# A change to a kernel

A Trainium2 kernel in Tile for eight cores. Each change is traced through the code before it is run; then its result is given, and at the end why.

## The inputs

From the reference program:

~~~python
D_MODEL = 1024
BATCH = 1
SEQ = 256
DEPTH = 2
CHUNK = 64
CONV_CH = 512
CONV_K = 31
RET_HEADS = 4
RET_DK = 64
RET_DV = 128
RET_QK_W = RET_HEADS * RET_DK
RET_V_W = RET_HEADS * RET_DV
MIX_W = CONV_CH + RET_V_W
IN_W = 2 * CONV_CH + 2 * RET_QK_W + 2 * RET_V_W
ROPE_BASE = 10000.0
D_FF = 3584
N_EXPERTS = 8
TOP_K = 2
MOE_BLOCK = 256
N_DENSE = (DEPTH + 1) // 2
N_MOE = DEPTH // 2
ALPHA = (2.0 * DEPTH) ** 0.25
BETA = (8.0 * DEPTH) ** -0.25
LN_EPS = 1e-5
kernel_name = 'hybrid_conv_retention_moe_block'
_drawn_inputs = setup_float32
def setup_float32(seed: int = 0) -> dict:
    key = jax.random.key(0)
    ks = jax.random.split(key, 20)
    def nrm(k, shape, scale):
        return jax.random.normal(k, shape, jnp.float32) * scale
    return {
        'x': nrm(ks[0], (BATCH, SEQ, D_MODEL), 1.0),
        'w_in': nrm(ks[1], (DEPTH, D_MODEL, IN_W), D_MODEL ** -0.5),
        'w_out': nrm(ks[2], (DEPTH, MIX_W, D_MODEL), BETA * MIX_W ** -0.5),
        'conv_w': nrm(ks[3], (DEPTH, CONV_K, CONV_CH), CONV_K ** -0.5),
        'conv_b': nrm(ks[4], (DEPTH, CONV_CH), 0.02),
        'conv_ln_g': 1.0 + nrm(ks[5], (DEPTH, CONV_CH), 0.02),
        'conv_ln_b': nrm(ks[6], (DEPTH, CONV_CH), 0.02),
        'ret_gn_g': 1.0 + nrm(ks[7], (DEPTH, RET_V_W), 0.02),
        'ln1_g': 1.0 + nrm(ks[8], (DEPTH, D_MODEL), 0.02),
        'ln1_b': nrm(ks[9], (DEPTH, D_MODEL), 0.02),
        'ln2_g': 1.0 + nrm(ks[10], (DEPTH, D_MODEL), 0.02),
        'ln2_b': nrm(ks[11], (DEPTH, D_MODEL), 0.02),
        'dense_w1': nrm(ks[12], (N_DENSE, D_MODEL, D_FF), D_MODEL ** -0.5),
        'dense_w3': nrm(ks[13], (N_DENSE, D_MODEL, D_FF), D_MODEL ** -0.5),
        'dense_w2': nrm(ks[14], (N_DENSE, D_FF, D_MODEL), BETA * D_FF ** -0.5),
        'moe_router': nrm(ks[15], (N_MOE, D_MODEL, N_EXPERTS), D_MODEL ** -0.5),
        'moe_w1': nrm(ks[16], (N_MOE, N_EXPERTS, D_MODEL, D_FF), D_MODEL ** -0.5),
        'moe_w3': nrm(ks[17], (N_MOE, N_EXPERTS, D_MODEL, D_FF), D_MODEL ** -0.5),
        'moe_w2': nrm(ks[18], (N_MOE, N_EXPERTS, D_FF, D_MODEL), BETA * D_FF ** -0.5),
    }
def setup_float32(seed=0):
    import zlib
    import numpy as np
    out = dict(_drawn_inputs(seed))
    spreads = {}
    factors = {'conv_b': 3.884, 'conv_ln_g': 4.613, 'conv_ln_b': 5.503, 'ret_gn_g': 6.316}
    for name, (base, spread) in spreads.items():
        noise = np.random.default_rng([zlib.crc32(name.encode()), seed]).standard_normal(out[name].shape)
        drawn = base * np.exp(spread * noise) if base else spread * noise
        out[name] = __import__('jax').numpy.asarray(drawn.astype(out[name].dtype))
    for name, factor in factors.items():
        out[name] = (out[name] * factor).astype(out[name].dtype)
    return out
def setup_inputs():
    return {k: jnp.asarray(v).astype(jnp.bfloat16) for k, v in setup_float32(0).items()}
~~~

## The kernel

This version passes the check below. Parts that the changes do not touch are left out, as marked.

~~~python
import numpy as np
import ml_dtypes
import concourse.bass as bass
from concourse import mybir
BF = mybir.dt.bfloat16
F32 = mybir.dt.float32
I32 = mybir.dt.int32
ACT = mybir.ActivationFunctionType
# ... lines 9 to 14 stand in the diff
FH = 1792
NF = 14
CAP = 256
BIG = 1000.0
def input_shard_spec():
    return {
# ... lines 21 to 24 left out
        "dense_w1": (None, None, A8),
        "dense_w3": (None, None, A8),
        "dense_w2": (None, A8, None),
        "moe_w1": (None, ("core_a", "core_b"), None, "hbm"),
        "moe_w3": (None, ("core_a", "core_b"), None, "hbm"),
        "moe_w2": (None, ("core_a", "core_b"), "hbm", None),
    }
def _tables():
# ... lines 33 to 53 left out
    lc[64:, 64:] = 1.0 / 128
    tri = (p[:, None] < p[None, :]).astype(np.float64)
    ones = np.ones((128, 128))
    sel4 = np.zeros((128, 128))
# ... lines 58 to 64 stand in the diff
def kernel(tc, ins, outs):
    nc = tc.nc
    out = outs[0]
    pid = nc.partition_id()
# ... lines 69 to 71 left out
    cb_d = nc.inline_tensor(cb_np, name="cst_bf")
    cf_d = nc.inline_tensor(cf_np, name="cst_fp")
    x = ins["x"]
    from contextlib import ExitStack
    with ExitStack() as es:
# ... lines 77 to 101 stand in the diff
        OFF_WO = OFF_A
        OFF_D1 = OFF_WO + 24576
        OFF_D3 = OFF_D1 + 7168
        OFF_D2 = OFF_D3 + 7168
# ... lines 106 to 118 stand in the diff
        VB = cst.tile([128, 2, 4], BF, name="VB")
        nc.gpsimd.memset(VB[:], 0.0)
        BT = cst.tile([128, 2, 8], BF, name="BT")
        nc.gpsimd.memset(BT[:], 0.0)
        with nc.allow_non_contiguous_dma(reason="small per-channel vectors"):
            cw = ins["conv_w"]
# ... lines 125 to 129 left out
            for two in range(2):
                nc.gpsimd.dma_start(out=VB[two * 64:two * 64 + 64, :, 0:1], in_=ins["conv_b"].rearrange("l (c o) -> c l o", o=1))
            nc.gpsimd.dma_start(out=VB[0:64, :, 1:2], in_=ins["conv_ln_g"].rearrange("l (c o) -> c l o", o=1))
            nc.gpsimd.dma_start(out=VB[64:128, :, 1:2], in_=ins["ret_gn_g"].rearrange("l (c o) -> c l o", o=1))
            for l in range(2):
                nc.gpsimd.dma_start(out=BT[0:64, l, :], in_=ins["conv_ln_b"][l].rearrange("(r p) -> p r", p=64))
        LNV = wk.tile([4, 4, 2, 256], BF, name="LNV", tag="k4", bufs=3)
        for i, n in enumerate(("ln1_g", "ln1_b", "ln2_g", "ln2_b")):
            nc.scalar.dma_start(out=LNV[:, i], in_=ins[n].rearrange("l (q f) -> q l f", q=4))
        xr = wk.tile([128, 256], BF, name="xr", tag="hk", bufs=6)
        xs = x[0, bass.ds(pid * 32, 32), :]
        for q in range(4):
            nc.scalar.dma_start(out=xr[q * 32:(q + 1) * 32, :], in_=xs[:, q * 256:(q + 1) * 256])
        def load_wout(l):
# ... lines 144 to 161 stand in the diff
        for e in range(2):
            for w, nm in enumerate(("moe_w1", "moe_w3")):
                tiles = []
                for c in range(2):
# ... lines 166 to 183 stand in the diff
        MHALF = cst.tile([128, 1], F32, name="MHALF")
        nc.gpsimd.memset(MHALF[:], -0.5)
        EPST = cst.tile([128, 1], F32, name="EPST")
        nc.gpsimd.memset(EPST[:], EPS)
        VF = cst.tile([128, 2, 4], F32, name="VF")
        nc.gpsimd.tensor_copy(out=VF[:], in_=VB[:])
        for l in range(2):
            nc.gpsimd.tensor_copy(out=SBs[l][0:64, :, 1, :],
                                  in_=VB[0:64, l, 1:2].unsqueeze(2).to_broadcast([64, 8, 32]))
        def swap_qk(l, eng):
            W = WIN[l]
            for half in range(2):
                dst = W[:, :, 256:384].rearrange("p k (a h f) -> p k a h f", a=2, h=2)[:, :, :, half, :]
                srcv = W[:, :, 128:256].rearrange("p k (a h f) -> p k a h f", a=2, h=2)[:, :, :, 1 - half, :]
                eng.tensor_copy(out=dst, in_=srcv)
        def make_dg(l):
            D = cst.tile([128, 16, 64], BF, name=f"DG{l}", tag="DG")
            nc.gpsimd.tensor_tensor(out=D[:], in0=IDD.unsqueeze(1).to_broadcast([128, 16, 64]),
                                    in1=WT[:, l, :].unsqueeze(2).to_broadcast([128, 16, 64]), op=ALU.mult)
            return D
        DG = [make_dg(0), None]
        swap_qk(0, nc.vector)
        swap_qk(1, nc.gpsimd)
        XT0 = wk.tile([128, 8, 256], BF, name="XT0", tag="k4", bufs=3)
        for a in range(2):
            p_ = pt((128, 8, 128), BF)
            for k in range(8):
# ... lines 211 to 245 stand in the diff
                nc.tensor.transpose(p_[:, j, :], hb[:, j * 128:(j + 1) * 128], IDENT)
            hts = wk.tile([128, 256], BF, tag="hk", name="hts", bufs=6)
            nc.vector.tensor_copy(out=hts[:], in_=p_[:].rearrange("p j c -> p (j c)"))
            HT = wk.tile([128, 8, 2, 4, 32], BF, tag="k4", name=name, bufs=3)
            exchange(HT[:].rearrange("p r j q t -> p r (j q t)"), hts[:], repeat="R p f -> S p R f")
            return lambda k: HT[:, :, k % 2, k // 2, :]
        res = wk.tile([128, 256], F32, name="res0", tag="hres", bufs=2)
        nc.vector.tensor_copy(out=res[:], in_=xr[:])
        def mixer(l, rhs_of, res):
            W = WIN[l]
            SB = SBs[l]
# ... lines 257 to 270 stand in the diff
            nc.vector.tensor_tensor(out=m2[:], in0=pqs[:, 0:256], in1=CS[:, 256:512], op=ALU.mult)
            Q = wk.tile([64, 256], BF, tag="hk", name="Q", bufs=6)
# ... lines 273 to 312 stand in the diff
            z, A = Z[:, :, 0, :], Z[:, :, 1, :]
            zq = wk.tile([128, 8, 32], BF, tag="hk", name="zq", bufs=6)
            nc.vector.tensor_tensor(out=zq[:], in0=z, in1=z, op=ALU.mult)
            pst = pt((128, 2, 4, 32))
            for w, src in ((0, z), (1, zq[:])):
                for R in range(8):
                    nc.tensor.matmul(pst[0:64, w], LC[:, 0:64], src[:, R, :].unsqueeze(1).to_broadcast([128, 4, 32]),
                                     start=(R == 0), stop=(R == 7), skip_group_check=True)
                for h in range(4):
                    for r2 in range(2):
                        nc.tensor.matmul(pst[64:128, w, h, :], LC[:, 64:128], src[:, 2 * h + r2, :],
                                         start=(r2 == 0), stop=(r2 == 1), skip_group_check=True)
            msq = wk.tile([128, 128], F32, tag="hk", name="msq", bufs=6)
            mean = pst[:, 0].rearrange("p h t -> p (h t)")
            e2 = pst[:, 1].rearrange("p h t -> p (h t)")
            nc.scalar.activation(out=msq[:], in_=mean, func=ACT.Square)
            zc = wk.tile([128, 4, 2, 32], F32, tag="w1", name="zc", bufs=4)
            nc.vector.tensor_tensor(out=zc[:], in0=z.rearrange("p (h two) t -> p h two t", two=2),
# ... lines 331 to 371 stand in the diff
            M = 128 if m < 3 else 64
            pa = pt((128, 2, 256))
            for w, D in ((0, D1), (1, D3)):
                for k in range(8):
                    nc.tensor.matmul(pa[0:M, w, :], D[:, k, m * 128:m * 128 + M], rhs1(k), start=(k == 0), stop=(k == 7),
                                     skip_group_check=True)
# ... lines 378 to 384 stand in the diff
                k = k2 * 2 + kk
                for m in range(4):
                    M = 128 if m < 3 else 64
# ... lines 388 to 408 stand in the diff
            off = OFF_D1 if e == 0 else OFF_W13
            for f in range(7):
                T = big.tile([128, 2, 1024], BF, name=f"w2_{e}{f}", offset=off)
# ... lines 412 to 420 stand in the diff
            for q in range(4):
# ... lines 422 to 427 stand in the diff
        nc.gpsimd.tensor_copy(out=RF[:], in_=RT[:])
        p_ = pt((128, 2, 128))
        for j in range(2):
            nc.tensor.transpose(p_[:, j, :], h3[:, j * 128:(j + 1) * 128], IDF[:])
        h3T = wk.tile([128, 2, 128], F32, name="h3T", tag="w1", bufs=4)
        nc.scalar.copy(out=h3T[:], in_=p_[:])
        plg = pt()
# ... lines 435 to 442 left out
        nc.vector.tensor_scalar(out=bs[:], in0=M8[:, 0:1], scalar1=M8[:, 1:2], scalar2=-0.5, op0=ALU.add, op1=ALU.mult)
# ... lines 444 to 449 left out
        for d in range(2):
            nc.vector.scalar_tensor_tensor(out=GS[:, :, d, :], in0=v4(tg), scalar=1.0, in1=v4(mk), op0=ALU.add, op1=ALU.mult)
        GT = wk.tile([128, 2, 2], F32, name="GT")
        exchange(GT[:], GS[:].rearrange("p j d e -> p (j d e)"), rearrange="R (a b) (S e) -> S (R b) a e", sizes={"a": 2, "S": 8})
        mb = wk.tile([128, 2, 2], BF, name="mb")
        nc.vector.tensor_scalar(out=mb[:], in0=GT[:], scalar1=0.0, scalar2=None, op0=ALU.is_gt)
        pp = pt()
        nc.tensor.matmul(pp[:, 0:4], TRI, mb[:].rearrange("p a e -> p (a e)"), start=True, stop=False, skip_group_check=True)
        nc.tensor.matmul(pp[:, 2:4], ONES, mb[:, 0, :], start=False, stop=True, skip_group_check=True)
        nc.tensor.matmul(pp[:, 8:10], ONES, mb[:, 0, :], start=True, stop=False, skip_group_check=True)
        nc.tensor.matmul(pp[:, 8:10], ONES, mb[:, 1, :], start=False, stop=True, skip_group_check=True)
        pos = wk.tile([128, 2, 2], F32, name="pos")
        nc.vector.scalar_tensor_tensor(out=pos[:].rearrange("p a e -> p (a e)"), in0=mb[:].rearrange("p a e -> p (a e)"),
                                       scalar=-BIG, in1=pp[:, 0:4], op0=ALU.mult, op1=ALU.add)
        CN = wk.tile([128, 4], F32, name="CN")
        nc.vector.tensor_scalar(out=CN[:, 0:2], in0=pp[:, 8:10], scalar1=8.0, scalar2=256.0, op0=ALU.max, op1=ALU.min)
        nc.vector.tensor_scalar(out=CN[:, 2:4], in0=pp[:, 8:10], scalar1=128.0, scalar2=255.0, op0=ALU.is_gt, op1=ALU.mult)
# ... lines 467 to 472 stand in the diff
            for a in range(2):
                nc.vector.tensor_scalar(out=S[e][:, a, :], in0=IOTA, scalar1=pos[:, a, e:e + 1], scalar2=None, op0=ALU.is_equal)
        for e in range(2):
            for a in range(2):
                nc.vector.tensor_scalar(out=SG[e][:, a, :], in0=IOTA, scalar1=pos[:, a, e:e + 1], scalar2=GT[:, a, e:e + 1],
                                        op0=ALU.is_equal, op1=ALU.mult)
# ... lines 479 to 494 stand in the diff
            p_ = pt((128, 2, 2, 128), BF)
            for sb in range(2):
                for a in range(2):
# ... lines 498 to 558 stand in the diff
            eng.dma_start(out=out[0, :, q * 256:(q + 1) * 256].rearrange("(r t) f -> t r f", t=32), in_=FO[q * 32:(q + 1) * 32])
~~~

## The check

Each version is built for the chip and then run in the instruction-level simulator with its race detector on. The run must end, and the outputs must be finite and agree with the reference within bounds. A version can fail by a data race, a semaphore race, a deadlock, NaN or inf, wrong values, a read of memory that it has not written, or a refusal by the build. The simulator fills memory that was never written with NaN and refuses most reads of bytes that still belong to an earlier tile. Tile gives a tile its slot at its first write; tiles of one tag take their slots in the order in which the code first writes them, while other ready work may be reordered; a deadlock over slots is found when the kernel is built.

## Change 1, to the kernel above

~~~diff
--- before.py
+++ after.py
@@ -9,6 +9,7 @@
 ALU = mybir.AluOpType
 AX = mybir.AxisListType
 GROUPS = [list(range(8))]
+SYNC = mybir.DependencyInfo(mybir.DependencyClass.Sync, mybir.DependencyReason.DATA)
 A8 = ("core_a", "core_b", "hbm")
 ALPHA = (2.0 * 2) ** 0.25
 EPS = 1e-5
@@ -58,7 +59,7 @@
     for q in range(4):
         sel4[q, q * 32:(q + 1) * 32] = 1.0
     cb = np.concatenate([ident, idd, lc, tri, ones, sel4], 1).astype(bf)
-    mq = 0.25 * ((p[:, None] % 32) == (p[None, :] % 32))
+    mq = (1.0 / 1024) * ((p[:, None] % 32) == (p[None, :] % 32))
     iota = np.broadcast_to(np.arange(256)[None, :] - BIG, (128, 256))
     cf = np.concatenate([mq, iota], 1).astype(np.float32)
     return cs, dm, cb, cf
@@ -77,25 +78,38 @@
         cst = es.enter_context(tc.sbuf_pool(name="cst", bufs=1))
         big = es.enter_context(tc.sbuf_pool(name="big", bufs=1))
         wk = es.enter_context(tc.sbuf_pool(name="wk", bufs=1))
-        ps = es.enter_context(tc.psum_pool(name="ps", bufs=8))
+        ps = es.enter_context(tc.psum_pool(name="ps", bufs=5))
+        pm = es.enter_context(tc.psum_pool(name="pm", bufs=3))
+        turn = [0]
         def pt(shape=(128, 512), dt=F32):
+            turn[0] = (turn[0] + 1) % 8 if turn[0] >= 0 else -1
+            if turn[0] in (1, 4, 6):
+                return pm.tile(list(shape), dt, tag="pm", name="pm")
             return ps.tile(list(shape), dt, tag="ps", name="ps")
+        window = []
+        def bulk(out, in_, eng=None, after=None):
+            d = (eng or nc.sync).dma_start(out=out, in_=in_)
+            if len(window) >= 5:
+                tc.add_manual_dep(d.ins, window[-5], SYNC)
+            if after is not None:
+                tc.add_manual_dep(d.ins, after, SYNC)
+            window.append(d.ins.name)
         xt = wk.tile([128, 2, 1024], BF, name="xt", tag="k4", bufs=3)
-        for a in range(2):
-            nc.sync.dma_start(out=xt[:, a, :], in_=x[0, a * 128:(a + 1) * 128, :])
+        nc.sync.dma_start(out=xt[:, 0, :], in_=x[0, 0:128, :])
+        nc.scalar.dma_start(out=xt[:, 1, :], in_=x[0, 128:256, :])
         CB = cst.tile([128, 704], BF, name="CB")
-        nc.scalar.dma_start(out=CB[:], in_=cb_d[:, :])
+        nc.sync.dma_start(out=CB[:], in_=cb_d[:, :])
         IDENT, IDD, LC, TRI, ONES = CB[:, 0:128], CB[:, 128:192], CB[:, 192:320], CB[:, 320:448], CB[:, 448:576]
         SEL4 = CB[0:4, 576:704]
         w_in, w_out = ins["w_in"], ins["w_out"]
-        def load_win(l, off):
+        h64 = (pid // 2) * 64
+        c64 = pid * 64
+        def load_win(l, off, engs, fn):
             W = big.tile([128, 8, 512], BF, name=f"win{l}", offset=off)
             src = w_in[l].rearrange("(k p) f -> p k f", p=128)
-            h64 = (pid // 2) * 64
-            c64 = pid * 64
-            for (dst, base, dyn) in ((128, 1024, h64), (192, 1280, h64), (384, 1536, c64),
-                                     (0, 0, c64), (64, 512, c64), (448, 2048, c64)):
-                nc.sync.dma_start(out=W[:, :, dst:dst + 64], in_=src[:, :, bass.ds(dyn + base, 64)])
+            for (dst, base, dyn), eng in zip(((0, 0, c64), (64, 512, c64), (128, 1024, h64), (192, 1280, h64),
+                                              (384, 1536, c64), (448, 2048, c64)), engs):
+                fn(W[:, :, dst:dst + 64], src[:, :, bass.ds(dyn + base, 64)], eng)
             return W
         OFF_W13 = 0
         OFF_A = 114688
@@ -106,13 +120,13 @@
         OFF_WI0 = OFF_D2 + 8192
         OFF_WI1 = OFF_WO + 16384
         WIN = [None, None]
-        WIN[0] = load_win(0, OFF_WI0)
+        WIN[0] = load_win(0, OFF_WI0, [nc.scalar, nc.sync] * 3, lambda o, i, e: e.dma_start(out=o, in_=i))
         CS = wk.tile([128, 512], F32, name="CS")
         nc.sync.dma_start(out=CS[:], in_=cs_d[:, :])
         DM = wk.tile([128, 384], F32, name="DM")
         nc.sync.dma_start(out=DM[:], in_=dm_d[bass.ds(pid // 2, 1), :, :].rearrange("o p f -> (o p) f"))
         CF = cst.tile([128, 384], F32, name="CF")
-        nc.scalar.dma_start(out=CF[:], in_=cf_d[:, :])
+        nc.sync.dma_start(out=CF[:], in_=cf_d[:, :])
         MQ, IOTA = CF[:, 0:128], CF[:, 128:384]
         WT = cst.tile([128, 2, 16], BF, name="WT")
         nc.gpsimd.memset(WT[:], 0.0)
@@ -144,18 +158,22 @@
             W = big.tile([128, 8, 1024], BF, name=f"wout{l}", offset=OFF_WO)
             lo = w_out[l, 0:512, :].rearrange("(r p) d -> p r d", p=64)
             hi = w_out[l, 512:1024, :].rearrange("(r p) d -> p r d", p=64)
-            nc.sync.dma_start(out=W[0:64], in_=lo)
-            nc.sync.dma_start(out=W[64:128], in_=hi)
+            for r in range(4):
+                bulk(W[0:64, 2 * r:2 * r + 2], lo[:, 2 * r:2 * r + 2])
+                bulk(W[64:128, 2 * r:2 * r + 2], hi[:, 2 * r:2 * r + 2])
             return W
         WOUT = [load_wout(0), None]
         D1 = big.tile([128, 8, 448], BF, name="D1", offset=OFF_D1)
         D3 = big.tile([128, 8, 448], BF, name="D3", offset=OFF_D3)
         D2 = big.tile([128, 4, 1024], BF, name="D2", offset=OFF_D2)
-        nc.sync.dma_start(out=D1[:], in_=ins["dense_w1"][0].rearrange("(k p) f -> p k f", p=128))
-        nc.sync.dma_start(out=D3[:], in_=ins["dense_w3"][0].rearrange("(k p) f -> p k f", p=128))
-        nc.sync.dma_start(out=D2[:, 0:3], in_=ins["dense_w2"][0, 0:384].rearrange("(m p) d -> p m d", p=128))
-        nc.sync.dma_start(out=D2[0:64, 3], in_=ins["dense_w2"][0, 384:448])
-        WIN[1] = load_win(1, OFF_WI1)
+        for D, nm in ((D1, "dense_w1"), (D3, "dense_w3")):
+            src = ins[nm][0].rearrange("(k p) f -> p k f", p=128)
+            for kk in range(4):
+                bulk(D[:, 2 * kk:2 * kk + 2], src[:, 2 * kk:2 * kk + 2])
+        for m in range(3):
+            bulk(D2[:, m], ins["dense_w2"][0, m * 128:(m + 1) * 128])
+        bulk(D2[0:64, 3], ins["dense_w2"][0, 384:448])
+        WIN[1] = load_win(1, OFF_WI1, [nc.sync] * 6, bulk)
         RT = wk.tile([128, 8, 8], BF, name="RT")
         nc.sync.dma_start(out=RT[:], in_=ins["moe_router"][0].rearrange("(k p) e -> p k e", p=128))
         W13 = [[None, None], [None, None]]
@@ -166,18 +184,12 @@
                     T = big.tile([128, 8, 896], BF, name=f"w13_{e}{w}{c}", offset=OFF_W13 + ((e * 2 + c) * 2 + w) * 14336)
                     tiles.append(T)
                 W13[e][w] = tiles
-        for e in range(2):
-            for c in range(2):
-                for w, nm in enumerate(("moe_w1", "moe_w3")):
-                    src = ins[nm][0, e].rearrange("(k p) f -> p k f", p=128)
-                    for kk in range(2):
-                        nc.sync.dma_start(out=W13[e][w][c][:, kk * 4:(kk + 1) * 4, :],
-                                          in_=src[:, kk * 4:(kk + 1) * 4, c * 896:(c + 1) * 896])
-        LNB = cst.tile([128, 4, 2, 256], BF, name="LNB")
-        for i in range(4):
-            p_ = pt()
-            nc.tensor.matmul(p_[:], SEL4, LNV[:, i].rearrange("q l f -> q (l f)"), start=True, stop=True)
-            nc.scalar.copy(out=LNB[:, i].rearrange("p l f -> p (l f)"), in_=p_[:])
+        def load_w13(e, c):
+            for w, nm in enumerate(("moe_w1", "moe_w3")):
+                src = ins[nm][0, e].rearrange("(k p) f -> p k f", p=128)
+                for kk in range(8):
+                    bulk(W13[e][w][c][:, kk, :], src[:, kk, c * 896:(c + 1) * 896])
+        load_w13(0, 0)
         SBs = [cst.tile([128, 8, 2, 32], BF, name=f"SB{l}") for l in range(2)]
         U = cst.tile([128, 288], BF, name="U")
         nc.gpsimd.memset(U[:], 0.0)
@@ -211,35 +223,44 @@
                 nc.tensor.transpose(p_[:, k, :], xt[:, a, k * 128:(k + 1) * 128], IDENT)
             nc.vector.tensor_copy(out=XT0[:, 0:4, a * 128:(a + 1) * 128], in_=p_[:, 0:4])
             nc.scalar.copy(out=XT0[:, 4:8, a * 128:(a + 1) * 128], in_=p_[:, 4:8])
+        LNB = cst.tile([128, 4, 2, 256], BF, name="LNB")
+        for i in range(4):
+            p_ = pt()
+            nc.tensor.matmul(p_[:], SEL4, LNV[:, i].rearrange("q l f -> q (l f)"), start=True, stop=True)
+            nc.scalar.copy(out=LNB[:, i].rearrange("p l f -> p (l f)"), in_=p_[:])
+        def prefetch(func, dep):
+            j = cst.tile([128, 1], F32, name="junk", tag="junk")
+            return nc.scalar.activation(out=j[0:dep.shape[0]], in_=dep, func=func)
         def exchange(dst, src, **kw):
             with tc.collective(replica_groups=GROUPS, shared_outs=[dst], sems=1) as cc:
                 inc = cc.remote_dma_broadcast_einops(dst, src, remote_sem=cc.sems[0], **kw)
                 cc.wait_inc(cc.sems[0], inc, acquire=[dst])
-        def layernorm(y, l, which, h32, hb):
-            st = wk.tile([128, 6], F32, tag="ln_st", name="st")
-            nc.vector.bn_stats(out=st[:], in_=y[:])
-            mv = wk.tile([128, 2], F32, tag="ln_mv", name="mv")
-            nc.vector.bn_aggr(out=mv[:], in_=st[:])
-            mv2 = wk.tile([128, 2], F32, tag="ln_mv2", name="mv2")
-            nc.vector.tensor_copy(out=mv2[:, 0:1], in_=mv[:, 0:1])
-            nc.vector.scalar_tensor_tensor(out=mv2[:, 1:2], in0=mv[:, 0:1], scalar=mv[:, 0:1], in1=mv[:, 1:2],
+        def residual_ln(po, res, l, which, h32, hb, nxt):
+            y = wk.tile([128, 256], F32, tag="y", name="y")
+            sm = wk.tile([128, 2], F32, tag="ln_sm", name="sm")
+            nc.vector.scalar_tensor_tensor(out=y[:], in0=res[:], scalar=ALPHA, in1=po, op0=ALU.mult, op1=ALU.add,
+                                           accum_out=sm[:, 0:1])
+            t = wk.tile([128, 256], F32, tag="w1", name="t", bufs=4)
+            nc.vector.scalar_tensor_tensor(out=t[:], in0=y[:], scalar=1.0, in1=y[:], op0=ALU.mult, op1=ALU.mult,
+                                           accum_out=sm[:, 1:2])
+            prefetch(ACT.Abs_reciprocal_sqrt, sm[:, 0:1])
+            p_ = pt()
+            nc.tensor.matmul(p_[:, 0:2], MQ, sm[:], start=True, stop=True)
+            var = wk.tile([128, 2], F32, tag="ln_var", name="var")
+            nc.vector.tensor_scalar(out=var[:, 0:1], in0=p_[:, 0:1], scalar1=p_[:, 0:1], scalar2=None, op0=ALU.mult)
+            nc.vector.tensor_scalar(out=var[:, 1:2], in0=p_[:, 1:2], scalar1=var[:, 0:1], scalar2=0.0, op0=ALU.subtract, op1=ALU.max)
+            rs = wk.tile([128, 1], F32, tag="ln_rs", name="rs")
+            nc.scalar.activation(out=rs[:], in_=var[:, 1:2], func=ACT.Abs_reciprocal_sqrt, bias=EPST[:])
+            yc = wk.tile([128, 256], F32, tag="w1", name="yc", bufs=4)
+            nc.vector.scalar_tensor_tensor(out=yc[:], in0=y[:], scalar=p_[:, 0:1], in1=LNB[:, which, l, :],
+                                           op0=ALU.subtract, op1=ALU.mult)
+            nc.vector.scalar_tensor_tensor(out=hb[:], in0=yc[:], scalar=rs[:], in1=LNB[:, which + 1, l, :],
                                            op0=ALU.mult, op1=ALU.add)
-            p_ = pt()
-            nc.tensor.matmul(p_[:, 0:2], MQ, mv2[:], start=True, stop=True)
-            ms = wk.tile([128, 2], F32, tag="ln_ms", name="ms")
-            nc.vector.tensor_copy(out=ms[:], in_=p_[:, 0:2])
-            var = wk.tile([128, 1], F32, tag="ln_var", name="var")
-            nc.vector.scalar_tensor_tensor(out=var[:], in0=ms[:, 0:1], scalar=ms[:, 0:1], in1=ms[:, 1:2],
-                                           op0=ALU.mult, op1=ALU.subtract)
-            nc.vector.tensor_scalar(out=var[:], in0=var[:], scalar1=-1.0, scalar2=EPS, op0=ALU.mult, op1=ALU.add)
-            rs = wk.tile([128, 1], F32, tag="ln_rs", name="rs")
-            nc.gpsimd.tensor_tensor(out=rs[:], in0=var[:], in1=MHALF[:], op=ALU.pow)
-            t = wk.tile([128, 256], F32, tag="w1", name="t", bufs=4)
-            nc.vector.tensor_scalar(out=t[:], in0=y[:], scalar1=ms[:, 0:1], scalar2=rs[:], op0=ALU.subtract, op1=ALU.mult)
-            nc.vector.tensor_tensor(out=t[:], in0=t[:], in1=LNB[:, which, l, :], op=ALU.mult)
-            nc.vector.tensor_tensor(out=hb[:], in0=t[:], in1=LNB[:, which + 1, l, :], op=ALU.add)
+            if nxt is not None:
+                prefetch(nxt, rs[:])
             if h32 is not None:
-                nc.vector.tensor_tensor(out=h32[:], in0=t[:], in1=LNB[:, which + 1, l, :], op=ALU.add)
+                nc.vector.scalar_tensor_tensor(out=h32[:], in0=yc[:], scalar=rs[:], in1=LNB[:, which + 1, l, :],
+                                               op0=ALU.mult, op1=ALU.add)
         def to_T_and_gather(hb, name):
             p_ = pt((128, 2, 128), BF)
             for j in range(2):
@@ -257,14 +278,22 @@
             def proj(c0, c1, out):
                 for k in range(8):
                     nc.tensor.matmul(out, W[:, k, c0:c1], rhs_of(k), start=(k == 0), stop=(k == 7))
+            pab = pt()
+            proj(0, 128, pab[:, 0:256])
             pqk = pt()
             proj(128, 256, pqk[:, 0:256])
             pqs = pt()
             proj(256, 384, pqs[:, 0:256])
-            pab = pt()
-            proj(0, 128, pab[:, 0:256])
-            pg = pt()
-            proj(384, 512, pg[:, 0:256])
+            th = wk.tile([64, 256], F32, tag="w1", name="th", bufs=4)
+            nc.scalar.activation(out=th[:], in_=pab[64:128, 0:256], func=ACT.Tanh, scale=0.5)
+            nc.vector.scalar_tensor_tensor(out=U[0:64, 30:286], in0=th[:], scalar=1.0, in1=pab[0:64, 0:256],
+                                           op0=ALU.add, op1=ALU.mult)
+            nc.vector.tensor_copy(out=U[64:128, 29:285], in_=U[0:64, 30:286])
+            pcv = pt()
+            for i in range(16):
+                for hf in range(2):
+                    nc.tensor.matmul(pcv[hf * 64:hf * 64 + 64, 0:128], DG[l][:, i, :],
+                                     U[:, 2 * i + 128 * hf:2 * i + 128 * hf + 128], start=(i == 0), stop=(i == 15))
             m1 = wk.tile([128, 256], F32, tag="w1", name="m1", bufs=4)
             m2 = wk.tile([128, 256], F32, tag="w1", name="m2", bufs=4)
             nc.vector.tensor_tensor(out=m1[:], in0=pqk[:, 0:256], in1=CS[:, 0:256], op=ALU.mult)
@@ -273,40 +302,33 @@
             K = wk.tile([64, 256], BF, tag="hk", name="K", bufs=6)
             nc.vector.tensor_tensor(out=Q[:], in0=m1[0:64], in1=m2[0:64], op=ALU.add)
             nc.vector.tensor_tensor(out=K[:], in0=m1[64:128], in1=m2[64:128], op=ALU.add)
-            V = wk.tile([128, 2, 64], BF, tag="V", name="V")
+            pg = pt()
+            proj(384, 512, pg[:, 0:256])
+            for hf in range(2):
+                nc.scalar.activation(out=SB[0:64, hf * 4:hf * 4 + 4, 0, :],
+                                     in_=pcv[hf * 64:hf * 64 + 64, 0:128].rearrange("p (s t) -> p s t", s=4),
+                                     func=ACT.Identity, bias=VF[hf * 64:hf * 64 + 64, l, 0:1])
             VTt = wk.tile([64, 256], BF, tag="hk", name="VTt", bufs=6)
             nc.scalar.copy(out=VTt[:], in_=pg[0:64, 0:256])
-            pv = pt((128, 2, 64), BF)
-            for a in range(2):
-                nc.tensor.transpose(pv[:, a, :], VTt[:, a * 128:(a + 1) * 128], IDENT[0:64, 0:64])
-            nc.vector.tensor_copy(out=V[:], in_=pv[:])
-            th = wk.tile([64, 256], F32, tag="w1", name="th", bufs=4)
-            nc.scalar.activation(out=th[:], in_=pab[64:128, 0:256], func=ACT.Tanh, scale=0.5)
-            nc.vector.scalar_tensor_tensor(out=U[0:64, 30:286], in0=th[:], scalar=1.0, in1=pab[0:64, 0:256],
-                                           op0=ALU.add, op1=ALU.mult)
-            nc.vector.tensor_copy(out=U[64:128, 29:285], in_=U[0:64, 30:286])
-            sg = wk.tile([128, 256], BF, tag="hk", name="sg", bufs=6)
-            nc.scalar.activation(out=sg[64:128, :], in_=pg[64:128, 0:256], func=ACT.Silu)
-            nc.vector.tensor_scalar(out=SB[64:128, :, 1, :], in0=sg[64:128, :].rearrange("p (s t) -> p s t", s=8),
-                                    scalar1=VF[64:128, l, 1:2], scalar2=None, op0=ALU.mult)
             psc = pt()
             nc.tensor.matmul(psc[:, 0:256], K[:, 0:128], Q[:], start=True, stop=True)
             nc.tensor.matmul(psc[:, 256:384], K[:, 128:256], Q[:, 128:256], start=True, stop=True)
             ST = wk.tile([128, 384], BF, tag="ST", name="ST")
             nc.vector.tensor_tensor(out=ST[:], in0=psc[:, 0:384], in1=DM[:], op=ALU.mult)
-            pcv = pt()
-            for i in range(16):
-                for hf in range(2):
-                    nc.tensor.matmul(pcv[hf * 64:hf * 64 + 64, 0:128], DG[l][:, i, :],
-                                     U[:, 2 * i + 128 * hf:2 * i + 128 * hf + 128], start=(i == 0), stop=(i == 15))
+            V = wk.tile([128, 2, 64], BF, tag="V", name="V")
+            pv = pt((128, 2, 64), BF)
+            for a in range(2):
+                nc.tensor.transpose(pv[:, a, :], VTt[:, a * 128:(a + 1) * 128], IDENT[0:64, 0:64])
+            nc.vector.tensor_copy(out=V[:], in_=pv[:])
+            sg = wk.tile([128, 256], BF, tag="hk", name="sg", bufs=6)
+            nc.scalar.activation(out=sg[64:128, :], in_=pg[64:128, 0:256], func=ACT.Silu)
+            prefetch(ACT.Abs_reciprocal_sqrt, sg[64:128, 0:1])
             pr = pt()
             nc.tensor.matmul(pr[64:128, 0:256], V[:, 0, :], ST[:, 0:256], start=True, stop=False)
             nc.tensor.matmul(pr[64:128, 128:256], V[:, 1, :], ST[:, 256:384], start=False, stop=True)
-            for hf in range(2):
-                nc.scalar.activation(out=SB[0:64, hf * 4:hf * 4 + 4, 0, :],
-                                     in_=pcv[hf * 64:hf * 64 + 64, 0:128].rearrange("p (s t) -> p s t", s=4),
-                                     func=ACT.Identity, bias=VF[hf * 64:hf * 64 + 64, l, 0:1])
             nc.vector.tensor_copy(out=SB[64:128, :, 0, :], in_=pr[64:128, 0:256].rearrange("p (s t) -> p s t", s=8))
+            nc.gpsimd.tensor_scalar(out=SB[64:128, :, 1, :], in0=sg[64:128, :].rearrange("p (s t) -> p s t", s=8),
+                                    scalar1=VF[64:128, l, 1:2], scalar2=None, op0=ALU.mult)
             Z = wk.tile([128, 8, 2, 32], BF, tag="Z", name="Z")
             exchange(Z[:].rearrange("p r s t -> p r (s t)"), SB[:].rearrange("p r s t -> p (r s t)"),
                      rearrange="R p (S f) -> S p R f")
@@ -331,41 +353,38 @@
                                     in1=pst[:, 0].unsqueeze(2).to_broadcast([128, 4, 2, 32]), op=ALU.subtract)
             vr = wk.tile([128, 128], F32, tag="hk", name="vr", bufs=6)
             nc.vector.tensor_tensor(out=vr[:], in0=e2, in1=msq[:], op=ALU.subtract)
-            nc.scalar.activation(out=vr[:], in_=vr[:], func=ACT.Sqrt, bias=EPST[:])
+            nc.vector.tensor_scalar(out=vr[:], in0=vr[:], scalar1=0.0, scalar2=None, op0=ALU.max)
             rsd = wk.tile([128, 4, 32], F32, tag="hk", name="rsd", bufs=6)
-            nc.vector.reciprocal(out=rsd[:].rearrange("p h t -> p (h t)"), in_=vr[:])
-            nc.vector.tensor_tensor(out=zc[:], in0=zc[:], in1=rsd[:].unsqueeze(2).to_broadcast([128, 4, 2, 32]), op=ALU.mult)
+            nc.scalar.activation(out=rsd[:].rearrange("p h t -> p (h t)"), in_=vr[:], func=ACT.Abs_reciprocal_sqrt, bias=EPST[:])
+            prefetch(ACT.Silu, rsd[:, 0, 0:1])
             zc8 = zc[:].rearrange("p h two t -> p (h two) t")
             nc.vector.tensor_tensor(out=zc8, in0=zc8, in1=A, op=ALU.mult)
-            MX = wk.tile([128, 8, 32], BF, tag="hk", name="MX", bufs=6)
-            nc.vector.tensor_tensor(out=MX[:], in0=zc8, in1=BT[:, l, :].unsqueeze(2).to_broadcast([128, 8, 32]), op=ALU.add)
+            nc.vector.tensor_tensor(out=zc[:], in0=zc[:], in1=rsd[:].unsqueeze(2).to_broadcast([128, 4, 2, 32]), op=ALU.mult)
             MX2 = wk.tile([128, 8, 32], BF, tag="hk", name="MX2", bufs=6)
-            nc.scalar.activation(out=MX2[0:64], in_=MX[0:64], func=ACT.Silu)
-            nc.scalar.copy(out=MX2[64:128], in_=MX[64:128])
+            MX = wk.tile([64, 8, 32], F32, tag="w1", name="MX", bufs=4)
+            nc.vector.tensor_tensor(out=MX[:], in0=zc8[0:64], in1=BT[0:64, l, :].unsqueeze(2).to_broadcast([64, 8, 32]), op=ALU.add)
+            nc.gpsimd.tensor_copy(out=MX2[64:128], in_=zc8[64:128])
+            nc.scalar.activation(out=MX2[0:64], in_=MX[:], func=ACT.Silu)
             po = pt()
             for R in range(8):
                 for q in range(4):
                     nc.tensor.matmul(po[q * 32:(q + 1) * 32, 0:256], MX2[:, R, :], WOUT[l][:, R, q * 256:(q + 1) * 256],
                                      start=(R == 0), stop=(R == 7), tile_position=(0, q * 32))
-            y = wk.tile([128, 256], F32, tag="y", name="y")
-            nc.vector.scalar_tensor_tensor(out=y[:], in0=res[:], scalar=ALPHA, in1=po[:, 0:256], op0=ALU.mult, op1=ALU.add)
-            return y
-        def reduce_tokens(PT, res, RZ):
-            exchange(RZ[:].rearrange("p r k t -> p r (k t)"), PT[:].rearrange("p s k t -> p (s k t)"),
+            return po[:, 0:256]
+        def send_half(PTh, RZh):
+            exchange(RZh.rearrange("p r k t -> p r (k t)"), PTh.rearrange("p s k t -> p (s k t)"),
                      rearrange="R p (S f) -> S p R f")
-            po = pt()
-            for q in range(4):
+        def sum_half(po, RZh, hf):
+            for q in range(2):
                 for j in range(2):
                     for R in range(8):
-                        nc.tensor.matmul(po[q * 32:(q + 1) * 32, j * 128:(j + 1) * 128], RZ[:, R, q * 2 + j, :], IDENT,
-                                         start=(R == 0), stop=(R == 7), tile_position=(0, q * 32), skip_group_check=True)
-            y = wk.tile([128, 256], F32, tag="y", name="y")
-            nc.vector.scalar_tensor_tensor(out=y[:], in0=res[:], scalar=ALPHA, in1=po[:, 0:256], op0=ALU.mult, op1=ALU.add)
-            return y
-        y = mixer(0, lambda k: XT0[:, k, :], res)
+                        qq = hf * 2 + q
+                        nc.tensor.matmul(po[qq * 32:(qq + 1) * 32, j * 128:(j + 1) * 128], RZh[:, R, q * 2 + j, :], IDENT,
+                                         start=(R == 0), stop=(R == 7), tile_position=(0, qq * 32), skip_group_check=True)
+        po = mixer(0, lambda k: XT0[:, k, :], res)
         h1 = wk.tile([128, 256], F32, tag="hres", name="h1", bufs=2)
         hb = wk.tile([128, 256], BF, tag="hk", name="hb", bufs=6)
-        layernorm(y, 0, 0, h1, hb)
+        residual_ln(po, res, 0, 0, h1, hb, ACT.Silu)
         rhs1 = to_T_and_gather(hb, "HT1")
         AC = big.tile([128, 4, 256], BF, name="AC", offset=OFF_WI0)
         for m in range(4):
@@ -378,7 +397,9 @@
             sa = wk.tile([128, 256], F32, tag="w1", name="sa", bufs=4)
             nc.scalar.activation(out=sa[0:M], in_=pa[0:M, 0, :], func=ACT.Silu)
             nc.vector.tensor_tensor(out=AC[0:M, m, :], in0=sa[0:M], in1=pa[0:M, 1, :], op=ALU.mult)
-        PT = wk.tile([128, 8, 8, 32], BF, tag="k4", name="PT", bufs=3)
+        ptt = wk.tile([128, 2, 8, 4, 32], BF, tag="k4", name="PT", bufs=3)
+        rzt = wk.tile([128, 2, 8, 4, 32], BF, tag="k4", name="RZ", bufs=3)
+        po = pt()
         for k2 in range(4):
             pp = pt((128, 2, 256))
             for kk in range(2):
@@ -388,21 +409,28 @@
                     nc.tensor.matmul(pp[:, kk, :], D2[0:M, m, k * 128:(k + 1) * 128], AC[0:M, m, :], start=(m == 0), stop=(m == 3),
                                      skip_group_check=True)
                 src = pp[:, kk, :].rearrange("p (s t) -> p s t", s=8)
+                dst = ptt[:, k // 4, :, k % 4, :]
                 if kk == 0:
-                    nc.scalar.copy(out=PT[:, :, k, :], in_=src)
+                    nc.scalar.copy(out=dst, in_=src)
                 else:
-                    nc.vector.tensor_copy(out=PT[:, :, k, :], in_=src)
-        y = reduce_tokens(PT, h1, wk.tile([128, 8, 8, 32], BF, tag="k4", name="RZ", bufs=3))
+                    nc.vector.tensor_copy(out=dst, in_=src)
+            if k2 % 2 == 1:
+                send_half(ptt[:, k2 // 2], rzt[:, k2 // 2])
+        for hf in range(2):
+            sum_half(po, rzt[:, hf], hf)
         h2 = wk.tile([128, 256], F32, tag="hres", name="h2", bufs=2)
         hb2 = wk.tile([128, 256], BF, tag="hk", name="hb2", bufs=6)
-        layernorm(y, 0, 2, h2, hb2)
+        residual_ln(po[:, 0:256], h1, 0, 2, h2, hb2, ACT.Silu)
         rhs2 = to_T_and_gather(hb2, "HT2")
+        load_w13(0, 1)
         WOUT[1] = load_wout(1)
+        load_w13(1, 0)
+        load_w13(1, 1)
         DG[1] = make_dg(1)
-        y = mixer(1, rhs2, h2)
+        po = mixer(1, rhs2, h2)
         h3 = wk.tile([128, 256], F32, tag="hres", name="h3", bufs=2)
         hb3 = wk.tile([128, 256], BF, tag="hk", name="hb3", bufs=6)
-        layernorm(y, 1, 0, h3, hb3)
+        residual_ln(po, h2, 1, 0, h3, hb3, ACT.Tanh)
         W2 = []
         for e in range(2):
             row = []
@@ -412,9 +440,12 @@
                 off += 4096
                 row.append(T)
             W2.append(row)
-        order = sorted(((e, f) for e in range(2) for f in range(7)), key=lambda ef: ef)
-        for e, f in order:
-            nc.sync.dma_start(out=W2[e][f][:], in_=ins["moe_w2"][0, e, f * 256:(f + 1) * 256].rearrange("(m p) d -> p m d", p=128))
+        def load_w2(e):
+            for f in range(7):
+                src = ins["moe_w2"][0, e, f * 256:(f + 1) * 256].rearrange("(m p) d -> p m d", p=128)
+                for m in range(2):
+                    bulk(W2[e][f][:, m], src[:, m])
+        load_w2(0)
         H = big.tile([128, 2, 4, 256], BF, name="H", offset=OFF_A)
         with tc.collective(replica_groups=GROUPS, shared_outs=[H[:]], sems=1) as cc:
             tot = 0
@@ -422,6 +453,10 @@
                 tot += cc.remote_dma_broadcast_einops(H[:, :, q, :], hb3[q * 32:(q + 1) * 32, :], remote_sem=cc.sems[0],
                                                       repeat="R (a b) f -> S (R b) a f", sizes={"a": 2})
             cc.wait_inc(cc.sems[0], tot, acquire=[H[:]])
+        turn[0] = -1
+        MP = [pm.tile([128, 2, 256], F32, tag="pm", name=f"mp{i}") for i in range(3)]
+        for i in range(3):
+            nc.vector.memset(MP[i][:], 0.0)
         IDF = wk.tile([128, 128], F32, name="IDF", tag="hk", bufs=6)
         nc.gpsimd.tensor_copy(out=IDF[:], in_=IDENT)
         RF = wk.tile([128, 8, 8], F32, name="RF")
@@ -467,6 +502,16 @@
         nc.vector.tensor_scalar(out=CN[:, 2:4], in0=CN[:, 2:4], scalar1=1.0, scalar2=None, op0=ALU.add)
         CI = wk.tile([128, 4], I32, name="CI")
         nc.vector.tensor_copy(out=CI[:], in_=CN[:])
+        for e in range(2):
+            for eng in (nc.tensor, nc.vector, nc.scalar):
+                n = eng.value_load(CI[0:1, e:e + 1], min_val=8, max_val=256)
+                eng.move_shape([eng.shape_register(e)], [[(1, n)]])
+                if eng is not nc.tensor:
+                    eng.move_shape([eng.shape_register(2 + e)], [[(1, n), (256, 2)]])
+            n = nc.tensor.value_load(CI[0:1, 2 + e:3 + e], min_val=1, max_val=256)
+            nc.tensor.move_shape([nc.tensor.shape_register(2 + e)], [[(1, n)]])
+        def dyn2(eng, ap, e):
+            return ap.shape_from_register(eng.shape_register(2 + e))
         S = [big.tile([128, 2, 256], BF, name=f"S{e}", offset=OFF_A + 4096 + 1024 * e) for e in range(2)]
         SG = [big.tile([128, 2, 256], BF, name=f"SG{e}", offset=OFF_A + 6144 + 1024 * e) for e in range(2)]
         for e in range(2):
@@ -479,16 +524,19 @@
         XG = [big.tile([128, 8, 256], BF, name=f"XG{e}", offset=OFF_A + 8192 + 4096 * e) for e in range(2)]
         for e in range(2):
             for k2 in range(4):
-                px = pt((128, 2, 256))
+                px = MP[(e * 4 + k2) % 3]
                 for kk in range(2):
                     k = k2 * 2 + kk
                     for a in range(2):
-                        nc.tensor.matmul(px[:, kk, :], H[:, a, k // 2, (k % 2) * 128:(k % 2) * 128 + 128], S[e][:, a, :],
+                        nc.tensor.matmul(px[:, kk, :].shape_from_register(nc.tensor.shape_register(e)),
+                                         H[:, a, k // 2, (k % 2) * 128:(k % 2) * 128 + 128],
+                                         S[e][:, a, :].shape_from_register(nc.tensor.shape_register(e)),
                                          start=(a == 0), stop=(a == 1), skip_group_check=True)
+                dst = XG[e][:, k2 * 2:k2 * 2 + 2, :]
                 if k2 % 2 == 0:
-                    nc.vector.tensor_copy(out=XG[e][:, k2 * 2:k2 * 2 + 2, :], in_=px[:])
+                    nc.vector.tensor_copy(out=dyn2(nc.vector, dst, e), in_=dyn2(nc.vector, px[:], e))
                 else:
-                    nc.scalar.copy(out=XG[e][:, k2 * 2:k2 * 2 + 2, :], in_=px[:])
+                    nc.scalar.activation(out=dyn2(nc.scalar, dst, e), in_=dyn2(nc.scalar, px[:], e), func=ACT.Identity)
         PGt = wk.tile([128, 2, 2, 8, 2, 16], BF, name="PG", tag="k4", bufs=3)
         PG = [[PGt[:, e, sb] for sb in range(2)] for e in range(2)]
         for e in range(2):
@@ -498,61 +546,94 @@
                     nc.tensor.transpose(p_[:, sb, a, :], SG[e][:, a, sb * 128:(sb + 1) * 128], IDENT)
             for sb in range(2):
                 nc.vector.tensor_copy(out=PG[e][sb], in_=p_[:, sb].rearrange("p a (r b) -> p r a b", r=8))
-        NN = CAP
-        AE = [big.tile([128, NF, 256], BF, name=f"AE{e}", offset=(OFF_A + 16384, OFF_W13 + 49152)[e]) for e in range(2)]
-        for e in range(2):
-            for f in range(NF):
-                pa = pt((128, 2, 256))
+        dyn = lambda ap, r: ap.shape_from_register(nc.tensor.shape_register(r))
+        AE = [big.tile([128, NF, 256], BF, name=f"AE{e}", offset=(OFF_A + 16384, OFF_W13 + 28672)[e]) for e in range(2)]
+        OFF_T = OFF_W13 + 28672 + 7168
+        Y = [big.tile([128, 2, 8, 128], BF, name=f"Y{e}", offset=OFF_T + e * 4096) for e in range(2)]
+        YT = [big.tile([128, 8, 256], BF, name=f"YT{e}", offset=OFF_T + 8192 + e * 4096) for e in range(2)]
+        pt2 = big.tile([128, 2, 8, 4, 32], BF, name="PT2", offset=OFF_T + 16384)
+        rz2 = wk.tile([128, 2, 8, 4, 32], BF, tag="k4", name="RZ2", bufs=3)
+        def up(e, fs):
+            for f in fs:
+                pa = MP[(f + e) % 3]
                 for w in range(2):
                     Wt = W13[e][w][f // 7]
                     for k in range(8):
-                        nc.tensor.matmul(pa[:, w, :], Wt[:, k, (f % 7) * 128:(f % 7) * 128 + 128], XG[e][:, k, :],
+                        nc.tensor.matmul(dyn(pa[:, w, :], e), Wt[:, k, (f % 7) * 128:(f % 7) * 128 + 128], dyn(XG[e][:, k, :], e),
                                          start=(k == 0), stop=(k == 7), skip_group_check=True)
                 sa = wk.tile([128, 256], F32, tag="w1", name="sa", bufs=4)
                 nc.scalar.activation(out=sa[:], in_=pa[:, 0, :], func=ACT.Silu)
                 nc.vector.tensor_tensor(out=AE[e][:, f, :], in0=sa[:], in1=pa[:, 1, :], op=ALU.mult)
-        Y = [big.tile([128, 2, 8, 128], BF, name=f"Y{e}", offset=OFF_W13 + 28672 + e * 4096) for e in range(2)]
-        for e in range(2):
-            YT = big.tile([128, 8, 256], BF, name=f"YT{e}", offset=OFF_W13 + 28672 + 8192 + 12288 * e)
-            for k2 in range(4):
-                py = pt((128, 2, 256))
+        def down(e, k2):
+            py = MP[(k2 + e) % 3]
+            for kk in range(2):
+                k = k2 * 2 + kk
+                for f in range(NF):
+                    nc.tensor.matmul(dyn(py[:, kk, :], e), W2[e][f // 2][:, f % 2, k * 128:(k + 1) * 128], dyn(AE[e][:, f, :], e),
+                                     start=(f == 0), stop=(f == NF - 1), skip_group_check=True)
+            dst = YT[e][:, k2 * 2:k2 * 2 + 2, :]
+            if k2 % 2 == 0:
+                nc.vector.tensor_copy(out=dyn2(nc.vector, dst, e), in_=dyn2(nc.vector, py[:], e))
+            else:
+                nc.scalar.activation(out=dyn2(nc.scalar, dst, e), in_=dyn2(nc.scalar, py[:], e), func=ACT.Identity)
+        def flip(e, k2):
+            p_ = pt((128, 2, 2, 128), BF)
+            for sb in range(2):
                 for kk in range(2):
-                    k = k2 * 2 + kk
-                    for f in range(NF):
-                        nc.tensor.matmul(py[:, kk, :], W2[e][f // 2][:, f % 2, k * 128:(k + 1) * 128], AE[e][:, f, :],
-                                         start=(f == 0), stop=(f == NF - 1), skip_group_check=True)
-                if k2 % 2 == 0:
-                    nc.vector.tensor_copy(out=YT[:, k2 * 2:k2 * 2 + 2, :], in_=py[:])
-                else:
-                    nc.scalar.copy(out=YT[:, k2 * 2:k2 * 2 + 2, :], in_=py[:])
-            for sb in range(2):
-                p_ = pt((128, 8, 128), BF)
-                for k in range(8):
-                    nc.tensor.transpose(p_[:, k, :], YT[:, k, sb * 128:(sb + 1) * 128], IDENT)
-                if sb == 0:
-                    nc.vector.tensor_copy(out=Y[e][:, sb], in_=p_[:])
-                else:
-                    nc.scalar.copy(out=Y[e][:, sb], in_=p_[:])
-        PT2 = big.tile([128, 8, 8, 32], BF, name="PT2", offset=OFF_W13 + 28672 + 12288)
-        for k2 in range(4):
+                    nc.tensor.transpose(p_[:, sb, kk, :], YT[e][:, k2 * 2 + kk, sb * 128:(sb + 1) * 128], IDENT)
+            dst = Y[e][:, :, k2 * 2:k2 * 2 + 2, :].rearrange("p s k d -> p s (k d)")
+            src = p_[:].rearrange("p s k d -> p s (k d)")
+            if e == 0:
+                nc.scalar.copy(out=dst, in_=src)
+            else:
+                nc.vector.tensor_copy(out=dst, in_=src)
+        def combine(k2):
             pp = pt((128, 2, 256))
             for kk in range(2):
                 k = k2 * 2 + kk
                 i = 0
                 for e in range(2):
                     for sb in range(2):
-                        nc.tensor.matmul(pp[:, kk, :], Y[e][:, sb, k, :], PG[e][sb].rearrange("p r a b -> p (r a b)"),
-                                         start=(i == 0), stop=(i == 3), skip_group_check=True)
+                        o, r = pp[:, kk, :], PG[e][sb].rearrange("p r a b -> p (r a b)")
+                        if sb == 1:
+                            o, r = dyn(o, 2 + e), dyn(r, 2 + e)
+                        nc.tensor.matmul(o, Y[e][:, sb, k, :], r, start=(i == 0), stop=(i == 3), skip_group_check=True)
                         i += 1
                 src = pp[:, kk, :].rearrange("p (s t) -> p s t", s=8)
+                dst = pt2[:, k // 4, :, k % 4, :]
                 if kk == 0:
-                    nc.scalar.copy(out=PT2[:, :, k, :], in_=src)
+                    nc.scalar.copy(out=dst, in_=src)
                 else:
-                    nc.vector.tensor_copy(out=PT2[:, :, k, :], in_=src)
-        y = reduce_tokens(PT2, h3, big.tile([128, 8, 8, 32], BF, name="RZ2", offset=OFF_W13 + 28672 + 16384))
+                    nc.vector.tensor_copy(out=dst, in_=src)
+            if k2 % 2 == 1:
+                send_half(pt2[:, k2 // 2], rz2[:, k2 // 2])
+        up(0, range(7))
+        load_w2(1)
+        up(0, range(7, NF))
+        for e in range(2):
+            nc.gpsimd.memset(YT[e][:], 0.0)
+        up(1, range(NF))
+        for k2 in range(4):
+            down(0, k2)
+            if k2 > 0:
+                flip(0, k2 - 1)
+        for k2 in range(4):
+            down(1, k2)
+            if k2 == 0:
+                flip(0, 3)
+            else:
+                flip(1, k2 - 1)
+            if k2 > 1:
+                combine(k2 - 2)
+        flip(1, 3)
+        combine(2)
+        combine(3)
+        po = pt()
+        for hf in range(2):
+            sum_half(po, rz2[:, hf], hf)
         hb4 = wk.tile([128, 256], BF, tag="hk", name="hb4", bufs=6)
-        layernorm(y, 1, 2, None, hb4)
-        FO = big.tile([128, 8, 256], BF, name="FO", offset=OFF_W13 + 28672 + 24576)
+        residual_ln(po[:, 0:256], h3, 1, 2, None, hb4, None)
+        FO = wk.tile([128, 8, 256], BF, name="FO", tag="k4", bufs=3)
         exchange(FO[:], hb4[:], repeat="R p f -> S p R f")
         for q in range(4):
             eng = (nc.sync, nc.scalar)[q % 2]
~~~

### Trace

1. Diff in order.
   - `SYNC` is added, and `mq` becomes 1/1024.
   - PSUM splits into `ps` (5) and `pm` (3), chosen by `turn`.
   - `bulk` chains DMAs through `window`.
   - `xt`, `CB`, `CF` and `WIN[0]` change queues.
   - `WOUT`, D1/D3/D2 and W13 loads are split, and part of W13 is loaded later.
   - `LNB` moves after `XT0`. `prefetch` is new. `layernorm` becomes `residual_ln`.
   - The mixer is reordered and its normalization uses `Abs_reciprocal_sqrt`.
   - Token reduction is split in halves (`ptt`, `rzt`).
   - `load_w2` is split per expert.
   - `MP` holds three banks, and shape registers bound the expert widths.
   - The MoE tail becomes up/down/flip/combine with new offsets, and `FO` and `RZ2` move to tag k4.

2. PSUM capacity and rotation. 5+3 = 8 one-bank slots.
   - Turns: XT0 takes 1 (pm), 2 (ps). LNB takes 3, 4 (pm), 5, 6 (pm).
   - Mixer 0: pab 7, pqk 0, pqs 1 (pm), pcv 2, pg 3, psc 4 (pm), pv 5, pr 6 (pm), pst 7, po 0. The layernorm `p_` takes 1 (pm).
   - Can a holder block its own reader? ps holders pab, pqk, pcv, pg and pv each have readers that need no later ps tile. The dense `po` is created before the `pp` tiles but first written in `sum_half`, so it holds nothing earlier.
   - After `turn[0] = -1` the expression keeps -1, so `pt` never asks for pm while MP holds all three. No cycle.

3. k4 slots, in first-write order: xt, LNV, XT0, HT1, ptt, rzt, HT2, PGt, rz2, FO, all 4096 bytes.
   - Does moving LNB later block? xt, LNV and XT0 fill three slots together, and LNB reads LNV before HT1 needs a slot.
   - HT2 needs HT1, which is finished after the D1/D3 matmuls. FO needs HT2's slot, free after mixer 1. Closed.
   - hres: h1 and h2 coexist in two slots after res0, then h2 and h3. Closed.

4. `residual_ln`. `sm` holds the sum of y and of y² over 256 columns. MQ sums four partitions with 1/1024, giving the mean and E[y²] over 1024.
   - `var[:, 0:1]` is mean², and `var[:, 1:2]` is max(E2 - mean², 0). `rs` is the reciprocal root with EPS as bias.
   - yc = (y - mean)·g and hb = yc·rs + b, algebraically as before.
   - PSUM operands: each instruction has at most one tensor input from PSUM. The Trainium skill, "PSUM — Partial Sum Buffer", excludes pointer scalars from that limit.
   - `accum_out` is taken as an add reduction; the printed lines do not settle it for op1=mult. A residual doubt.

5. `prefetch` writes `junk`, which nobody reads. Arguments are sm, rs, one rsd column and one silu column. Could 1/sqrt of zero give inf? Only for an exact zero, which random inputs do not suggest. Partition counts match: 64 for sg[64:128], 128 otherwise.

6. Mixer reorder. th is read from pab, then U is written in 30:286 and shifted, then pcv reads U: writers precede the reader.
   - The hf groups of pcv use partitions 0-63 and 64-127, separate quadrants, so the start flags do not clear each other.
   - The gpsimd `tensor_scalar` reads sg and VF and writes SB, all SBUF. The gpsimd copy to MX2[64:128] also stays in SBUF.
   - (z-mean)·A·rsd equals the old order. MX covers only 64 rows, and ret rows have zero BT. vr is clamped before the root.

7. Halved reduction. For k=5, the destination is `ptt[:, 1, :, 1, :]`. In `sum_half` hf=1, q=0, j=1 reads index 1 and writes qq=2, columns 128:256, which is the old q=2, j=1.
   - A start at j=1 clears bits of a quadrant whose j=0 group is complete.
   - Each half is sent after its four k are written (k2=1, k2=3). Each wait acquires its own half, so `sum_half` reads received bytes.

8. `bulk`. The sixth DMA depends on the first, the seventh on the second: always earlier entries, so the chain has no cycle.
   - A sync-queue DMA may wait for compute. WOUT[1] waits for mixer 0's reads, and W2[1] waits for `up(0, range(7))`. What those need was loaded earlier.
   - After `load_w2(1)` only the final output uses sync.

9. Overlays in bytes. W2[1] is 0..28672, exactly W13 e0 c0, read by f=0..6 before it in code.
   - AE1 is 28672..35840, Y0 to 39936, Y1 to 44032, YT0 to 48128, YT1 to 52224, PT2 to 56320. All lie inside e0 c1 (28672..57344), last read by `up(0, range(7, NF))`. The memsets and AE1 writes come after it.
   - W2[0] is 139264..167936, over D1, D3, D2 and part of WIN0/AC, dead by then. AE0 is 131072..138240 over WIN1, dead after mixer 1. XG ends at 131072. No live overlap.

10. Register widths. CN counts clamp to 8..256, and registers 2+e on PE become 1 or 256. For n=100, px receives columns 0:100 in both halves, dyn2 copies (1,100),(256,2), and up reads the same 100 columns.
   - Does the full read of `pa[:, 0, :]` meet unwritten PSUM? MP was memset to 0.0, so columns past n are zero or stale finite values. AE past n is not read by down.
   - YT past n was memset to 0, and flip reads all 256 columns. PG rows past the count are zero because no pos matches.
   - In combine, for count ≤128 the sb=1 term has zero gates, so one column suffices. The first matmul is full width. This closes.
   - Tracking of shape registers by the builder is not shown.

11. Schedule of the tail. combine(0) runs at k2=2 after flip(1,0) and flip(1,1). combine(1) follows flip(1,2). flip(1,3) precedes combine(2) and combine(3). flip(0,3) runs at k2=0. Every Y block is written first.
   - MP in down: (k2+e)%3 gives 0,1,2,0, then 1,2,0,1. In up, ACT reads half 0 and DVE needs `sa` first, so the two do not read the bank together.

12. Space. Of the layernorm scratch, st, mv, mv2 and ms go and sm and junk come, with var growing by 4 bytes: a net shrink. FO, RZ and RZ2 reuse k4 slots of unchanged size. No growth.

13. Weighing. No fault follows from the printed lines. The riskiest new access is the full-width read of banks and tiles written only to n columns, closed by `nc.vector.memset(MP[i][:], 0.0)` and `nc.gpsimd.memset(YT[e][:], 0.0)`. Lesser doubts are the accumulation semantics and the builder's handling of registers and manual dependencies. A pass is forecast.

Verdict before the run: it passes the check (chance of passing: 77 in 100).

### Result

The version passed the check.

## Why change 1 passed

A near version read memory that it had not written, or went out of bounds:

~~~text
concourse.bass_interp.WorkerFailure: Worker process crashed during simulation: 1 (exit code 1), 2 (exit code 1), 3 (exit code 1), 5 (exit code 1), 6 (exit code 1), 7 (exit code 1), 8 (exit code 1)
Worker 1 raised RuntimeError: Attempt to read data for psum tensor ps_1204 (id: 44) accessed memory that's potentially conflicting with
- ps_520 (line 83, id: 20)
(The other workers' errors are in this exception's `raised`, and on stderr.)
~~~

From that version to this one (the hunks that bear on the fault; 2 others are left out):

~~~diff
--- before.py
+++ after.py
@@ -79,6 +79,11 @@
         big = es.enter_context(tc.sbuf_pool(name="big", bufs=1))
         wk = es.enter_context(tc.sbuf_pool(name="wk", bufs=1))
-        ps = es.enter_context(tc.psum_pool(name="ps", bufs=8))
+        ps = es.enter_context(tc.psum_pool(name="ps", bufs=5))
+        pm = es.enter_context(tc.psum_pool(name="pm", bufs=3))
+        turn = [0]
         def pt(shape=(128, 512), dt=F32):
+            turn[0] = (turn[0] + 1) % 8 if turn[0] >= 0 else -1
+            if turn[0] in (1, 4, 6):
+                return pm.tile(list(shape), dt, tag="pm", name="pm")
             return ps.tile(list(shape), dt, tag="ps", name="ps")
         window = []
@@ -449,4 +454,8 @@
                                                       repeat="R (a b) f -> S (R b) a f", sizes={"a": 2})
             cc.wait_inc(cc.sems[0], tot, acquire=[H[:]])
+        turn[0] = -1
+        MP = [pm.tile([128, 2, 256], F32, tag="pm", name=f"mp{i}") for i in range(3)]
+        for i in range(3):
+            nc.vector.memset(MP[i][:], 0.0)
         IDF = wk.tile([128, 128], F32, name="IDF", tag="hk", bufs=6)
         nc.gpsimd.tensor_copy(out=IDF[:], in_=IDENT)
@@ -498,6 +507,10 @@
                 n = eng.value_load(CI[0:1, e:e + 1], min_val=8, max_val=256)
                 eng.move_shape([eng.shape_register(e)], [[(1, n)]])
+                if eng is not nc.tensor:
+                    eng.move_shape([eng.shape_register(2 + e)], [[(1, n), (256, 2)]])
             n = nc.tensor.value_load(CI[0:1, 2 + e:3 + e], min_val=1, max_val=256)
             nc.tensor.move_shape([nc.tensor.shape_register(2 + e)], [[(1, n)]])
+        def dyn2(eng, ap, e):
+            return ap.shape_from_register(eng.shape_register(2 + e))
         S = [big.tile([128, 2, 256], BF, name=f"S{e}", offset=OFF_A + 4096 + 1024 * e) for e in range(2)]
         SG = [big.tile([128, 2, 256], BF, name=f"SG{e}", offset=OFF_A + 6144 + 1024 * e) for e in range(2)]
@@ -512,5 +525,5 @@
         for e in range(2):
             for k2 in range(4):
-                px = pt((128, 2, 256))
+                px = MP[(e * 4 + k2) % 3]
                 for kk in range(2):
                     k = k2 * 2 + kk
@@ -520,8 +533,9 @@
                                          S[e][:, a, :].shape_from_register(nc.tensor.shape_register(e)),
                                          start=(a == 0), stop=(a == 1), skip_group_check=True)
+                dst = XG[e][:, k2 * 2:k2 * 2 + 2, :]
                 if k2 % 2 == 0:
-                    nc.vector.tensor_copy(out=XG[e][:, k2 * 2:k2 * 2 + 2, :], in_=px[:])
+                    nc.vector.tensor_copy(out=dyn2(nc.vector, dst, e), in_=dyn2(nc.vector, px[:], e))
                 else:
-                    nc.scalar.copy(out=XG[e][:, k2 * 2:k2 * 2 + 2, :], in_=px[:])
+                    nc.scalar.activation(out=dyn2(nc.scalar, dst, e), in_=dyn2(nc.scalar, px[:], e), func=ACT.Identity)
         PGt = wk.tile([128, 2, 2, 8, 2, 16], BF, name="PG", tag="k4", bufs=3)
         PG = [[PGt[:, e, sb] for sb in range(2)] for e in range(2)]
@@ -542,5 +556,5 @@
         def up(e, fs):
             for f in fs:
-                pa = pt((128, 2, 256))
+                pa = MP[(f + e) % 3]
                 for w in range(2):
                     Wt = W13[e][w][f // 7]
~~~

The weakest place is `up`. The matmuls write `dyn(pa[:, w, :], e)`, only n columns (8 to 256), yet `in_=pa[:, 0, :]` and `in1=pa[:, 1, :]` read all 256.

Here `pa = MP[(f + e) % 3]` is one of three tiles kept for the whole tail, each fully written by `nc.vector.memset(MP[i][:], 0.0)`. Columns past n therefore hold zero or finite values from earlier use of the same tile. `turn[0] = -1` keeps `pt` out of `pm` while MP holds its three banks. The extra AE columns are not read, because `down` bounds `AE[e][:, f, :]` by the same register. The gather copies of `px` are now bounded by `dyn2`.

The near version took a fresh `pt((128, 2, 256))` for each `px` and `pa`. It wrote n columns and then read the full tile (`in_=px[:]`, `pa[:, 0, :]`). Its message says a read of `ps_1204` met bytes that `ps_520` still held. The message names no instruction; the copies of `px`, first of these in the code, already make such a read whenever n is below 256. How its `down` copies read `py` is not printed; `dyn2` itself is new in the repair.

The deciding rule, no read of bytes that still belong to an earlier tile, is the check's and is shown by the message. The PSUM page supports the data side: `first_mm` clears bits, not data.

The trace in hindsight. Step 10 decided it: it asked whether the full `pa[:, 0, :]` read meets unwritten PSUM and closed it with the memset. Step 2 added that `pt` leaves `pm` alone.

Step 3 is false in "all 4096 bytes": PGt is 2·2·8·2·16 = 1024 bf16 elements, 2048 bytes. The slot is sized to the largest tile, so nothing changes.

The pass settles, for the simulator, the open doubts on `accum_out` (step 4), zero arguments of `prefetch` (step 5) and the builder's handling of shape registers and manual dependencies (steps 10 and 13). Those rested on behaviour the code does not print. On a chip they were not run.

To carry over. When matmul widths become register-bounded, compare every later read of that PSUM tile with the written columns. A full-width read needs a full write of that same tile first, and the tile must stay allocated.
